# A change to a kernel

A Trainium2 kernel in Tile. Each change is traced through the code before it is run; then its result is given, and at the end why.

## The inputs

From the reference program:

~~~python
D_MODEL = 2048
BATCH = 1
SEQ = 256
DEPTH = 1
PLE_DIM = 256
N_HEADS = 16
HEAD_DIM = 128
D_ATTN = N_HEADS * HEAD_DIM
D_RNN = ((4 * D_MODEL // 3 + 255) // 256) * 256
N_RNN_BLOCKS = 16
RNN_BLOCK = D_RNN // N_RNN_BLOCKS
CONV_WIDTH = 4
LRU_C = 8.0
D_FF = ((8 * D_MODEL + 3 * 256 - 1) // (3 * 256)) * 256
Q_BLOCK = 128
EPS = 1e-6
IN_WIDTHS = (D_RNN, D_RNN, D_ATTN, D_ATTN, D_ATTN, D_MODEL, D_MODEL)
D_IN = sum(IN_WIDTHS)
IN_SPLIT_POINTS = tuple(int(v) for v in np.cumsum(IN_WIDTHS)[:-1])
kernel_name = "hybrid_rglru_stickbreaking_block"
_drawn_inputs = setup_inputs
def setup_inputs(seed: int = 0) -> dict:
    key = jax.random.key(seed)
    ks = jax.random.split(key, 24)
    f32 = jnp.float32
    def nrm(k, shape, fan_in):
        return jax.random.normal(k, shape, f32) * (fan_in ** -0.5)
    def gain(k, shape):
        return 1.0 + 0.02 * jax.random.normal(k, shape, f32)
    u = jax.random.uniform(ks[9], (DEPTH, D_RNN), f32, 0.9, 0.999)
    s = u ** (1.0 / LRU_C)
    lru_lambda = jnp.log(s) - jnp.log1p(-s)
    return {
        "x": jax.random.normal(ks[0], (BATCH, SEQ, D_MODEL), f32),
        "p": jax.random.normal(ks[1], (DEPTH, BATCH, SEQ, PLE_DIM), f32),
        "g_mix": gain(ks[2], (DEPTH, D_MODEL)),
        "w_in": nrm(ks[3], (DEPTH, D_MODEL, D_IN), D_MODEL),
        "conv_w": nrm(ks[4], (DEPTH, CONV_WIDTH, D_RNN), CONV_WIDTH),
        "conv_b": 0.02 * jax.random.normal(ks[5], (DEPTH, D_RNN), f32),
        "w_rg_a": nrm(ks[6], (DEPTH, N_RNN_BLOCKS, RNN_BLOCK, RNN_BLOCK), RNN_BLOCK),
        "b_rg_a": 0.02 * jax.random.normal(ks[7], (DEPTH, D_RNN), f32),
        "w_rg_x": nrm(ks[8], (DEPTH, N_RNN_BLOCKS, RNN_BLOCK, RNN_BLOCK), RNN_BLOCK),
        "b_rg_x": 0.02 * jax.random.normal(ks[10], (DEPTH, D_RNN), f32),
        "lru_lambda": lru_lambda,
        "q_gain": gain(ks[11], (DEPTH, HEAD_DIM)),
        "k_gain": gain(ks[12], (DEPTH, HEAD_DIM)),
        "w_rnn_out": nrm(ks[13], (DEPTH, D_RNN, D_MODEL), D_RNN),
        "w_attn_out": nrm(ks[14], (DEPTH, D_ATTN, D_MODEL), D_ATTN),
        "w_o": nrm(ks[15], (DEPTH, D_MODEL, D_MODEL), D_MODEL),
        "g_ffn": gain(ks[16], (DEPTH, D_MODEL)),
        "w_ffn_gu": nrm(ks[17], (DEPTH, D_MODEL, 2 * D_FF), D_MODEL),
        "w_ffn_down": nrm(ks[18], (DEPTH, D_FF, D_MODEL), D_FF),
        "g_ple": gain(ks[19], (DEPTH, D_MODEL)),
        "w_ple_gate": nrm(ks[20], (DEPTH, D_MODEL, D_MODEL), D_MODEL),
        "w_ple_proj": nrm(ks[21], (DEPTH, PLE_DIM, D_MODEL), PLE_DIM),
    }
def setup_inputs(seed=0):
    import zlib
    import numpy as np
    out = dict(_drawn_inputs(seed))
    spreads = {}
    factors = {'g_mix': 5.507,
     'b_rg_a': 8.0,
     'b_rg_x': 8.0,
     'q_gain': 8.0,
     'k_gain': 8.0,
     'g_ffn': 4.468,
     'g_ple': 64.0,
     'conv_b': 2.697}
    for name, (base, spread) in spreads.items():
        noise = np.random.default_rng([zlib.crc32(name.encode()), seed]).standard_normal(out[name].shape)
        drawn = base * np.exp(spread * noise) if base else spread * noise
        out[name] = __import__('jax').numpy.asarray(drawn.astype(out[name].dtype))
    for name, factor in factors.items():
        out[name] = (out[name] * factor).astype(out[name].dtype)
    return out
~~~

## The kernel

This version passes the check below.

~~~python
import math
from contextlib import ExitStack
import concourse.bass as bass
import concourse.tile as tile
from concourse import mybir
from concourse._compat import with_exitstack
F32 = mybir.dt.float32
F32R = mybir.dt.float32r
AF = mybir.ActivationFunctionType
ALU = mybir.AluOpType
P = 128
S = 256
D = 2048
DR = 2816
DA = 2048
DFF = 5632
PLE = 256
NB = 16
RB = DR // NB
HD = 128
EPS = 1e-6
KD = D // P
KR = DR // P
NPR = KR // 2
NPD = KD // 2
NHP = 8
FQ = [12, 10, 12, 10]
FQ0 = [0, 12, 22, 34]
NEG = -1e30
C_XR, C_GR, C_Q, C_K, C_V, C_GTR, C_GTA = 0, 22, 44, 60, 76, 92, 108
PC_CW, PC_CB, PC_BA, PC_BX, PC_LAM = 0, 88, 110, 132, 154
PC_GM, PC_GF, PC_GP, PC_QG, PC_KG = 176, 192, 208, 224, 225
NPC = 226
def rg_k_tiles(j):
    b0 = (P * j) // RB
    b1 = (P * j + P - 1) // RB
    k0 = (RB * b0) // P
    k1 = (RB * (b1 + 1) - 1) // P
    return list(range(k0, k1 + 1))
GATE_R_AT = {1: 0, 3: 1, 5: 2, 7: 3, 8: 4, 9: 5}
def plan():
    out = []
    def proj(c0, p):
        for e in range(2):
            m = c0 + 2 * p + e
            out.append((("in", m), [("in", k, m) for k in range(KD)]))
    def gates(p):
        t = []
        for w in ("rga", "rgx"):
            for e in range(2):
                t += [(w, k, 2 * p + e) for k in rg_k_tiles(2 * p + e)]
        if len(t) <= 16:
            out.append((("rg", p), t))
        else:
            h = len(t) // 2
            out.append((("rg", p), t[:h]))
            out.append((("rg2", p), t[h:]))
    def dense(w, m, ks, tag=0):
        out.append(((w, m, tag), [(w, k, m) for k in ks]))
    proj(C_XR, 0)
    for p in range(NPR):
        if p + 1 < NPR:
            proj(C_XR, p + 1)
        proj(C_GR, p)
        gates(p)
        if p in GATE_R_AT:
            proj(C_GTR, GATE_R_AT[p])
    for g in range(len(GATE_R_AT), NPD):
        proj(C_GTR, g)
    for m in range(KD):
        dense("ro", m, range(KR))
    for hp in range(NHP):
        proj(C_Q, hp)
        proj(C_K, hp)
        for h in range(2):
            out.append((("v", hp, h), [("in", k, C_V + 2 * hp + e)
                                       for k in range(8 * h, 8 * h + 8) for e in range(2)]))
    for p in range(4):
        proj(C_GTA, p)
    for p in range(NPD):
        dense("ao", 2 * p, range(KD))
        dense("ao", 2 * p + 1, range(KD))
        if p + 4 < NPD:
            proj(C_GTA, p + 4)
    for m in range(KD):
        dense("wo", m, range(KD))
    def gu(q):
        for f in range(FQ0[q], FQ0[q] + FQ[q], 2):
            for m in (f, f + 1, 44 + f, 45 + f):
                dense("gu", m, range(KD))
    def down(q):
        for m in range(KD):
            dense("dn", m, range(FQ0[q], FQ0[q] + FQ[q]), q)
    gu(0)
    gu(1)
    down(0)
    gu(2)
    down(1)
    gu(3)
    down(2)
    down(3)
    for p in range(NPD):
        if p % 4 == 0:
            out.append((("pp", p), [("pp", k, m) for m in range(2 * p, 2 * p + 8)
                                    for k in range(2)]))
        dense("pg", 2 * p, range(KD))
        dense("pg", 2 * p + 1, range(KD))
    return out
PLAN = plan()
def cuts_of(i, nt):
    if i == 0:
        return [0, 2, 8, nt]
    n = -(-nt // 8)
    return [round(nt * j / n) for j in range(n + 1)]
CHUNKS = []
OFFS = []
LAST = []
WTOT = 0
for _i, (_k, _t) in enumerate(PLAN):
    _c = cuts_of(_i, len(_t))
    for _a, _b in zip(_c[:-1], _c[1:]):
        CHUNKS.append((_i, _a, _b))
        OFFS.append(WTOT)
        WTOT += P * P * (_b - _a)
    LAST.append(len(CHUNKS))
class Stream:
    def __init__(self, nc, w, p32, phl, ahead_dma, ahead_split):
        self.nc, self.w = nc, w
        self.p32, self.phl = p32, phl
        self.ad, self.asp = ahead_dma, ahead_split
        self.n_dma = self.n_split = self.pos = 0
        self.raw, self.parts = {}, {}
    def dma_to(self, n):
        n = min(n, len(CHUNKS))
        while self.n_dma < n:
            j = self.n_dma
            i, a, b = CHUNKS[j]
            c = P * (b - a)
            t = self.p32.tile([P, 1024], F32, tag="w32", name=f"w32_{j}")
            src = self.w[OFFS[j]:OFFS[j] + P * c].rearrange("(p c) -> p c", p=P)
            self.nc.sync.dma_start(t[:, :c], src)
            self.raw[j] = t
            self.n_dma += 1
    def split_to(self, n):
        n = min(n, len(CHUNKS))
        self.dma_to(n)
        while self.n_split < n:
            j = self.n_split
            i, a, b = CHUNKS[j]
            t = self.raw.pop(j)
            c = P * (b - a)
            hi = self.phl.tile([P, 1024], F32R, tag="whi", name=f"whi_{j}")
            lo = self.phl.tile([P, 1024], F32R, tag="wlo", name=f"wlo_{j}")
            self.nc.scalar.activation(hi[:, :c], t[:, :c], AF.Copy)
            self.nc.vector.tensor_tensor(lo[:, :c], t[:, :c], hi[:, :c].bitcast(F32), ALU.subtract)
            res = self.parts.setdefault(i, [])
            for x in range(b - a):
                s = slice(x * P, (x + 1) * P)
                res.append((hi[:, s], lo[:, s], hi, lo, x * P))
            self.n_split += 1
    def take(self, key):
        i = self.pos
        assert PLAN[i][0] == key, (PLAN[i][0], key)
        self.pos += 1
        n = LAST[i]
        self.split_to(n)
        self.dma_to(n + self.ad)
        self.split_to(n + self.asp)
        return self.parts.pop(i)
@with_exitstack
def tile_hybrid_block(ctx: ExitStack, tc: tile.TileContext, xT: bass.AP, pT: bass.AP,
                      prm: bass.AP, w: bass.AP, out: bass.AP):
    nc = tc.nc
    cst = ctx.enter_context(tc.tile_pool(name="cst", bufs=1))
    p32 = ctx.enter_context(tc.tile_pool(name="p32", bufs=4))
    phl = ctx.enter_context(tc.tile_pool(name="phl", bufs=4))
    act = ctx.enter_context(tc.tile_pool(name="act", bufs=1))
    pps = ctx.enter_context(tc.tile_pool(name="pps", bufs=8, space=bass.MemoryType.PSUM))
    NT = {"A": (8, 1024), "B": (11, 1024), "C": (8, 512), "X": (4, 1024), "T": (13, 512)}
    cnt = [0]
    def tl(tag, dt=F32):
        cnt[0] += 1
        n, c = NT[tag]
        return act.tile([P, c], dt, tag=tag, name=f"{tag}_{cnt[0]}", bufs=n)
    def psum():
        cnt[0] += 1
        return pps.tile([P, 512], F32, tag="ps", name=f"ps_{cnt[0]}")
    def f32(ap):
        return ap.bitcast(F32)
    def tt(o, a, b, op):
        nc.vector.tensor_tensor(o, a, b, op)
    def stt(o, a, s, b, op0, op1):
        nc.vector.scalar_tensor_tensor(o, a, s, b, op0, op1)
    def actv(o, i, f, **kw):
        nc.scalar.activation(o, i, f, **kw)
    S_ = Stream(nc, w, p32, phl, 4, 2)
    def load_x(t, i):
        nc.sync.dma_start(t, xT[:, 2 * i:2 * i + 2, :].rearrange("p k s -> p (k s)"))
    prm_sb = cst.tile([P, NPC], F32, tag="prm", name="prm_sb")
    nc.scalar.dma_start(prm_sb, prm)
    xt = [tl("C") for _ in range(NPD)]
    load_x(xt[0], 0)
    S_.dma_to(1)
    load_x(xt[1], 1)
    load_x(xt[2], 2)
    S_.dma_to(2)
    for i in range(3, NPD):
        load_x(xt[i], i)
    S_.dma_to(4)
    def pc(base, j):
        return prm_sb[:, base + j:base + j + 1]
    ones = cst.tile([P, P], F32, tag="ones", name="ones")
    nc.vector.memset(ones, 1.0)
    eps_t = cst.tile([P, 1], F32, tag="eps", name="eps_t")
    nc.vector.memset(eps_t, EPS)
    one_t = cst.tile([P, 1], F32, tag="one", name="one_t")
    nc.vector.memset(one_t, 1.0)
    zero_t = cst.tile([P, 1], F32, tag="zero", name="zero_t")
    nc.vector.memset(zero_t, 0.0)
    ones_r = cst.tile([P, P], F32R, tag="onesr", name="ones_r")
    nc.vector.tensor_copy(ones_r, ones)
    tmp = tl("T")
    later_r = cst.tile([P, P], F32R, tag="laterr", name="later_r")
    nc.gpsimd.affine_select(tmp[:, :P], ones, [[-1, P]], ALU.is_gt, 0.0, base=0, channel_multiplier=1)
    nc.vector.tensor_copy(later_r, tmp[:, :P])
    ident_r = cst.tile([P, P], F32R, tag="identr", name="ident_r")
    tmp2 = tmp[:, P:2 * P]
    nc.gpsimd.affine_select(tmp2, ones, [[-1, P]], ALU.is_equal, 0.0, base=0, channel_multiplier=1)
    nc.vector.tensor_copy(ident_r, tmp2)
    zt = tl("T")
    z256 = zt[:, :256]
    nc.vector.memset(z256, 0.0)
    neg = []
    for kt in range(2):
        m = cst.tile([P, 256], F32R, tag=f"neg{kt}", name=f"neg{kt}")
        tm = zt[:, 256:] if kt else tmp[:, 256:]
        nc.gpsimd.affine_select(tm, z256, [[1, 256]], ALU.is_gt, NEG, base=-P * kt,
                                channel_multiplier=-1)
        nc.vector.tensor_copy(m, tm)
        neg.append(m)
    w1t = []
    for n in ("h", "l"):
        t = cst.tile([P, 512], F32R, tag=f"w1{n}", name=f"w1{n}")
        nc.gpsimd.memset(t.bitcast(F32), 0.0)
        w1t.append(t)
    lam = prm_sb[:, PC_LAM:PC_LAM + KR]
    sc = [cst.tile([P, KR], F32, tag=f"sc{i}", name=f"sc{i}") for i in range(6)]
    actv(sc[0], lam, AF.Abs)
    actv(sc[0], sc[0], AF.Exp, scale=-1.0)
    nc.vector.tensor_scalar(sc[1], sc[0], 2.0, None, ALU.add)
    nc.vector.reciprocal(sc[1], sc[1])
    tt(sc[0], sc[0], sc[1], ALU.mult)
    tt(sc[1], sc[0], sc[0], ALU.mult)
    nc.vector.tensor_scalar(sc[2], sc[1], 1.0 / 17.0, None, ALU.mult)
    for d in (15.0, 13.0, 11.0, 9.0, 7.0, 5.0, 3.0):
        stt(sc[2], sc[2], 1.0 / d, sc[1], ALU.add, ALU.mult)
    stt(sc[2], sc[2], 1.0, sc[0], ALU.add, ALU.mult)
    nc.vector.tensor_scalar(sc[3], lam, -1.0, 0.0, ALU.mult, ALU.max)
    stt(sc[3], sc[2], 2.0, sc[3], ALU.mult, ALU.add)
    cA = cst.tile([P, KR], F32, tag="cA", name="cA")
    cT = cst.tile([P, KR], F32, tag="cT", name="cT")
    nc.vector.tensor_scalar(cA, sc[3], -8.0, None, ALU.mult)
    nc.vector.tensor_scalar(cT, sc[3], -4.0, None, ALU.mult)
    qg = cst.tile([P, 1], F32, tag="qg", name="qg")
    nc.vector.tensor_scalar(qg, pc(PC_QG, 0), 1.0 / math.sqrt(HD), None, ALU.mult)
    def rsqrt_mean(o, ps, n):
        actv(o, ps, AF.Ln, scale=1.0 / n, bias=eps_t)
        actv(o, o, AF.Exp, scale=-0.5)
    rstd = [cst.tile([P, 256], F32, tag=f"rstd{i}", name=f"rstd{i}") for i in range(3)]
    def parts(t):
        v = t.rearrange("p (e x s) -> p e x s", e=2, x=2)
        return v[:, :, 0, :], v[:, :, 1, :]
    def pair(t):
        return t.rearrange("p (e s) -> p e s", e=2)
    def split(src, tag):
        t = tl(tag, F32R)
        hi, lo = parts(t)
        actv(hi, pair(src), AF.Copy)
        tt(lo, pair(src), f32(hi), ALU.subtract)
        return t
    def rhs(pairs, k):
        o = (k % 2) * 512
        return pairs[k // 2][:, o:o + 512]
    def mm(ps, wt, x, first, last):
        wide = lambda: nc.tensor.matmul(ps, wt[0], x, start=first, stop=last)
        low = lambda: nc.tensor.matmul(ps[:, :256], wt[1], x[:, :256], start=False, stop=False)
        if first:
            wide()
            low()
        else:
            low()
            wide()
    def mm3(o, wt, xh, xl, start, stop):
        nc.tensor.matmul(o, wt[0], xh, start=start, stop=False)
        nc.tensor.matmul(o, wt[0], xl, start=False, stop=False)
        nc.tensor.matmul(o, wt[1], xh, start=False, stop=stop)
    def evac(o, ps):
        actv(o, ps[:, 256:], AF.Copy)
        tt(o, ps[:, :256], o, ALU.add)
    def dense(keys, xs, n, mid=None):
        res = []
        for e, key in enumerate(keys):
            ps = psum()
            wt = S_.take(key)
            for k in range(n):
                mm(ps, wt[k], rhs(xs, k), k == 0, k == n - 1)
            res.append(ps)
            if e == 0 and mid is not None:
                mid()
        return res
    def dense_sum(keys, xs, n, tag, mid=None):
        t = tl(tag)
        pss = dense(keys, xs, n, mid)
        for e in range(2):
            evac(t[:, e * 256:e * 256 + 256], pss[e])
        return t
    def in_keys(c0, p):
        return [("in", c0 + 2 * p), ("in", c0 + 2 * p + 1)]
    def norm_parts(x1, acc, first, gcol, p, tag, sq=True):
        t = tl(tag, F32R)
        hi, lo = parts(t)
        for e in range(2):
            s = slice(e * 256, e * 256 + 256)
            actv(hi[:, e, :], x1[:, s], AF.Identity, scale=pc(gcol, 2 * p + e))
            stt(lo[:, e, :], x1[:, s], pc(gcol, 2 * p + e), f32(hi[:, e, :]), ALU.mult,
                ALU.subtract)
        if sq:
            norm_sq(x1, acc, first)
        return t
    def norm_sq(x1, acc, first):
        if first:
            actv(acc, x1, AF.Square)
        else:
            q = tl("T")
            actv(q, x1, AF.Square)
            tt(acc, acc, q, ALU.add)
    def norm_end(acc, r):
        pn = psum()
        for e in range(2):
            nc.tensor.matmul(pn[:, :256], ones, acc[:, e * 256:e * 256 + 256], start=(e == 0),
                             stop=(e == 1))
        rsqrt_mean(r, pn[:, :256], D)
    def scaled(t, r):
        for e in range(2):
            s = slice(e * 256, e * 256 + 256)
            tt(t[:, s], t[:, s], r, ALU.mult)
    acc0 = tl("T")
    xg = [norm_parts(xt[i], None, False, PC_GM, i, "B", False) for i in range(NPD)]
    h = []
    def norm_x():
        for i in range(NPD):
            norm_sq(xt[i], acc0, i == 0)
        norm_end(acc0, rstd[0])
    def norm_h():
        for i in range(NPD):
            for e in range(2):
                s = slice(e * 256, e * 256 + 256)
                stt(xt[i][:, s], xt[i][:, s], pc(PC_GM, 2 * i + e), rstd[0], ALU.mult, ALU.mult)
            h.append(split(xt[i], "A"))
    xc, xcs, gel, y, gtr = {}, {}, {}, [], [None] * NPD
    def from_h(c0, p, tag, early=False, mid=None):
        t = dense_sum(in_keys(c0, p), xg if early else h, KD, tag, mid)
        if early:
            scaled(t, rstd[0])
        return t
    def rnn_x(p, early=False, mid=None):
        s_ = from_h(C_XR, p, "T", early, mid)
        t = tl("T")
        for e in range(2):
            j = 2 * p + e
            o = e * 256
            actv(t[:, o:o + 256], s_[:, o:o + 256], AF.Identity, scale=pc(PC_CW, 3 * KR + j),
                 bias=pc(PC_CB, j))
            for d in range(1, 4):
                stt(t[:, o + d:o + 256], s_[:, o:o + 256 - d], pc(PC_CW, (3 - d) * KR + j),
                    t[:, o + d:o + 256], ALU.mult, ALU.add)
        xc[p] = t
        xcs[p] = split(t, "X")
    def rnn_g(p, early=False):
        g = from_h(C_GR, p, "T", early)
        actv(g, g, AF.Gelu_apprx_tanh)
        gel[p] = g
    def rnn_gates(p):
        i = S_.pos
        wts = S_.take(("rg", p))
        if PLAN[i + 1][0] == ("rg2", p):
            wts = wts + S_.take(("rg2", p))
        n = 0
        pss = []
        for _ in range(2):
            ps = psum()
            for e in range(2):
                ks = rg_k_tiles(2 * p + e)
                for x, k in enumerate(ks):
                    t = rhs(xcs, k)
                    mm3(ps[:, e * 256:e * 256 + 256], wts[n], t[:, :256], t[:, 256:], x == 0,
                        x == len(ks) - 1)
                    n += 1
            pss.append(ps)
        r, i_, a = tl("T"), tl("T"), tl("T")
        for e in range(2):
            s = slice(e * 256, e * 256 + 256)
            actv(r[:, s], pss[0][:, s], AF.Sigmoid, bias=pc(PC_BA, 2 * p + e))
        for e in range(2):
            s = slice(e * 256, e * 256 + 256)
            actv(i_[:, s], pss[1][:, s], AF.Sigmoid, bias=pc(PC_BX, 2 * p + e))
        for e in range(2):
            s = slice(e * 256, e * 256 + 256)
            actv(a[:, s], r[:, s], AF.Exp, scale=cA[:, 2 * p + e:2 * p + e + 1])
        for e in range(2):
            s = slice(e * 256, e * 256 + 256)
            actv(r[:, s], r[:, s], AF.Tanh, scale=cT[:, 2 * p + e:2 * p + e + 1])
        nc.vector.tensor_scalar(r, r, -1.0, 1e-30, ALU.mult, ALU.max)
        actv(r, r, AF.Sqrt)
        tt(i_, i_, xc[p], ALU.mult)
        stt(r, a, 1.0, r, ALU.add, ALU.mult)
        tt(i_, i_, r, ALU.mult)
        for e in range(2):
            s = slice(e * 256, e * 256 + 256)
            nc.vector.tensor_tensor_scan(r[:, s], a[:, s], i_[:, s], 0.0, ALU.mult, ALU.add)
        tt(r, r, gel[p], ALU.mult)
        y.append(split(r, "B"))
    def gate_r(g):
        t = from_h(C_GTR, g, "C")
        actv(t, t, AF.Sigmoid)
        gtr[g] = t
    rnn_x(0, True, norm_x)
    for p in range(NPR):
        if p + 1 < NPR:
            rnn_x(p + 1, p == 0, norm_h if p == 0 else None)
        rnn_g(p, p == 0)
        rnn_gates(p)
        if p in GATE_R_AT:
            gate_r(GATE_R_AT[p])
    for g in range(len(GATE_R_AT), NPD):
        gate_r(g)
    for p in range(NPD):
        t = dense_sum([("ro", 2 * p + e, 0) for e in range(2)], y, KR, "T")
        tt(gtr[p], t, gtr[p], ALU.mult)
    mix_r = gtr
    qs, ks, vs, zst, ost = {}, {}, {}, {}, []
    def qk_a(t):
        sq = tl("T")
        actv(sq, t, AF.Square)
        sh, sl = tl("T", F32R), tl("T", F32R)
        actv(sh, sq, AF.Copy)
        tt(sl, sq, f32(sh), ALU.subtract)
        return t, sh, sl
    def qk_b(st, gain):
        t, sh, sl = st
        pn = psum()
        nc.tensor.matmul(pn, ones_r, sh, start=True, stop=False)
        nc.tensor.matmul(pn, ones_r, sl, start=False, stop=True)
        r = tl("T")
        rsqrt_mean(r, pn, HD)
        stt(t, t, gain, r, ALU.mult, ALU.mult)
        return split(t, "X")
    def v_proj(hp, mid):
        pa, pb = psum(), psum()
        for hf in range(2):
            if hf:
                mid()
            wt = S_.take(("v", hp, hf))
            for x in range(8):
                k = 8 * hf + x
                _, _, hi, lo, off = wt[2 * x]
                wh, wl = hi[:, off:off + 256], lo[:, off:off + 256]
                xx = rhs(h, k)
                for t, ps in enumerate((pa, pb)):
                    xh, xl = xx[:, t * P:t * P + P], xx[:, 256 + t * P:256 + t * P + P]
                    o = ps[:, :256]
                    nc.tensor.matmul(o, xh, wh, start=(k == 0), stop=False)
                    nc.tensor.matmul(o, xh, wl, start=False, stop=False)
                    nc.tensor.matmul(o, xl, wh, start=False, stop=(k == KD - 1))
        t = tl("B", F32R)
        hi, lo = parts(t)
        for e, ps in enumerate((pa, pb)):
            actv(hi[:, e, :], ps[:, :256], AF.Copy)
            tt(lo[:, e, :], ps[:, :256], f32(hi[:, e, :]), ALU.subtract)
        vs[hp] = t
    Z3 = [P, 768]
    def z3(dt, tag):
        cnt[0] += 1
        return act.tile(Z3, dt, tag=tag, name=f"{tag}_{cnt[0]}", bufs=1)
    def halves(ps1):
        return ps1.rearrange("p (h q) -> p h q", h=2)[:, :, P:]
    def part1(t):
        return t[:, 512:].rearrange("p (h q) -> p h q", h=2)
    def att_z(hp):
        qt, kt_ = qs.pop(hp), ks.pop(hp)
        pss = []
        for kt in range(2):
            ps = psum()
            for e in range(2):
                o = ps[:, e * 256:e * 256 + 256]
                q_, k_ = rhs([qt], e), rhs([kt_], e)
                c = kt * P
                nc.tensor.matmul(o, ident_r, neg[kt], start=True, stop=False)
                mm3(o, (k_[:, c:c + P], k_[:, 256 + c:256 + c + P]), q_[:, :256], q_[:, 256:],
                    False, True)
            pss.append(ps)
        zz = [(pss[0], lambda t: t[:, :512]), (halves(pss[1]), part1)]
        e_, nk = z3(F32, "ze"), z3(F32, "znk")
        for zp, v in zz:
            actv(v(e_), zp, AF.Abs)
        actv(e_, e_, AF.Exp, scale=-1.0)
        actv(e_, e_, AF.Ln, bias=one_t)
        for zp, v in zz:
            stt(v(nk), zp, 0.0, v(e_), ALU.max, ALU.add)
        nh, nl = z3(F32R, "znh"), z3(F32R, "znl")
        actv(nh, nk, AF.Copy)
        tt(nl, nk, f32(nh), ALU.subtract)
        for zp, v in zz:
            stt(v(e_), zp, 0.0, v(e_), ALU.min, ALU.subtract)
        zst[hp] = (e_, nh, nl)
    def att_e(hp):
        ls, nh, nl = zst.pop(hp)
        p0, p1 = psum(), psum()
        nc.tensor.matmul(p0, later_r, nh[:, :512], start=True, stop=False)
        nc.tensor.matmul(p0, later_r, nl[:, :512], start=False, stop=False)
        o = halves(p0)
        nc.tensor.matmul(o, ones_r, part1(nh), start=False, stop=False)
        nc.tensor.matmul(o, ones_r, part1(nl), start=False, stop=True)
        nc.tensor.matmul(p1[:, :256], later_r, nh[:, 512:], start=True, stop=False)
        nc.tensor.matmul(p1[:, :256], later_r, nl[:, 512:], start=False, stop=True)
        tt(ls[:, :512], ls[:, :512], p0, ALU.subtract)
        tt(ls[:, 512:], ls[:, 512:], p1[:, :256], ALU.subtract)
        actv(ls, ls, AF.Exp)
        wh, wl = tl("T", F32R), tl("T", F32R)
        w1h, w1l = w1t
        actv(wh, ls[:, :512], AF.Copy)
        actv(halves(w1h), part1(ls), AF.Copy)
        tt(wl, ls[:, :512], f32(wh), ALU.subtract)
        tt(halves(w1l), part1(ls), f32(halves(w1h)), ALU.subtract)
        zst[hp] = ((wh, wl), (w1h, w1l))
    def att_o(hp):
        ws = zst.pop(hp)
        vt = vs.pop(hp)
        ps = psum()
        for e in range(2):
            o = ps[:, e * 256:e * 256 + 256]
            s = slice(e * 256, e * 256 + 256)
            for kt in range(2):
                v_ = rhs([vt], kt)
                c = e * P
                mm3(o, (v_[:, c:c + P], v_[:, 256 + c:256 + c + P]), ws[kt][0][:, s],
                    ws[kt][1][:, s], kt == 0, kt == 1)
        ost.append(split(ps, "B"))
    gta = {}
    def gate_a(g, mid=None):
        t = from_h(C_GTA, g, "T", mid=mid)
        actv(t, t, AF.Sigmoid)
        gta[g] = t
    qa, ka = {}, {}
    def norm_q(hp):
        qs[hp] = qk_b(qa.pop(hp), qg)
    def norm_k(hp):
        ks[hp] = qk_b(ka.pop(hp), pc(PC_KG, 0))
    for hp in range(NHP):
        qa[hp] = qk_a(from_h(C_Q, hp, "T", mid=(lambda: att_z(hp - 1)) if hp else None))
        ka[hp] = qk_a(from_h(C_K, hp, "T", mid=lambda: norm_q(hp)))
        if hp:
            att_e(hp - 1)
        v_proj(hp, lambda: norm_k(hp))
        if hp:
            att_o(hp - 1)
    gate_a(0, lambda: att_z(NHP - 1))
    gate_a(1)
    att_e(NHP - 1)
    gate_a(2)
    att_o(NHP - 1)
    gate_a(3)
    mix = []
    for p in range(NPD):
        t = dense_sum([("ao", 2 * p + e, 0) for e in range(2)], ost, KD, "T")
        g = gta.pop(p)
        tt(t, t, g, ALU.mult)
        tt(t, t, mix_r[p], ALU.add)
        if p + 4 < NPD:
            gate_a(p + 4)
        mix.append(split(t, "B" if p < 3 else "A"))
    def add_to(t, pss):
        for e in range(2):
            o = t[:, e * 256:e * 256 + 256]
            tt(o, pss[e][:, 256:], o, ALU.add)
            tt(o, pss[e][:, :256], o, ALU.add)
    x1, hg = [], []
    acc = tl("T")
    for p in range(NPD):
        xr = tl("C")
        load_x(xr, p)
        add_to(xr, dense([("wo", 2 * p + e, 0) for e in range(2)], mix, KD))
        x1.append(xr)
        hg.append(norm_parts(xr, acc, p == 0, PC_GF, p, "B"))
    norm_end(acc, rstd[1])
    acts = {}
    def gu(q):
        res = []
        for i, f in enumerate(range(FQ0[q], FQ0[q] + FQ[q], 2)):
            g = dense_sum([("gu", f + e, 0) for e in range(2)], hg, KD, "T")
            scaled(g, rstd[1])
            actv(g, g, AF.Silu)
            u = dense_sum([("gu", 44 + f + e, 0) for e in range(2)], hg, KD, "T")
            scaled(u, rstd[1])
            tt(u, u, g, ALU.mult)
            res.append(split(u, "A" if q % 2 == 0 or i >= 3 else "B"))
        acts[q] = res
    def down(q, last=None):
        a = acts.pop(q)
        for p in range(NPD):
            add_to(x1[p], dense([("dn", 2 * p + e, q) for e in range(2)], a, FQ[q]))
            if last is not None:
                last(p)
    gu(0)
    gu(1)
    down(0)
    gu(2)
    down(1)
    gu(3)
    down(2)
    hg3 = []
    acc2 = tl("T")
    pt = tl("T")
    nc.sync.dma_start(pt, pT.rearrange("p k s -> p (k s)"))
    pts = [split(pt, "X")]
    down(3, lambda p: hg3.append(norm_parts(x1[p], acc2, p == 0, PC_GP, p, "B")))
    norm_end(acc2, rstd[2])
    ppw = None
    for p in range(NPD):
        if p % 4 == 0:
            ppw = S_.take(("pp", p))
        pp = tl("T")
        for e in range(2):
            ps = psum()
            for k in range(2):
                mm(ps, ppw[4 * (p % 4) + 2 * e + k], rhs(pts, k), k == 0, k == 1)
            evac(pp[:, e * 256:e * 256 + 256], ps)
        for e in range(2):
            s = slice(e * 256, e * 256 + 256)
            ps = dense([("pg", 2 * p + e, 0)], hg3, KD)[0]
            t = tl("T")[:, :256]
            evac(t, ps)
            tt(t, t, rstd[2], ALU.mult)
            actv(t, t, AF.Sigmoid)
            tt(t, t, pp[:, s], ALU.mult)
            tt(t, t, x1[p][:, s], ALU.add)
            nc.sync.dma_start(out[:, 2 * p + e, :], t)
    assert S_.pos == len(PLAN)
def _pack_weights(np, mats):
    blocks = []
    for j, a, e in CHUNKS:
        tiles = PLAN[j][1][a:e]
        b = np.empty((P, len(tiles), P), np.float32)
        for i, (wn, k, m) in enumerate(tiles):
            b[:, i, :] = mats[wn][k * P:(k + 1) * P, m * P:(m + 1) * P]
        blocks.append(b.reshape(-1))
    return np.concatenate(blocks)
def kernel(x, p, g_mix, w_in, conv_w, conv_b, w_rg_a, b_rg_a, w_rg_x, b_rg_x, lru_lambda,
           q_gain, k_gain, w_rnn_out, w_attn_out, w_o, g_ffn, w_ffn_gu, w_ffn_down, g_ple,
           w_ple_gate, w_ple_proj):
    import numpy as np
    import concourse.bacc as _bacc
    import concourse.tile as _tile
    from concourse.bass_utils import run_bass_kernel_spmd as _run
    def arr(a):
        return np.asarray(a)
    def block_diag(wb):
        wb = arr(wb)[0]
        full = np.zeros((DR, DR), np.float32)
        for n in range(NB):
            full[n * RB:(n + 1) * RB, n * RB:(n + 1) * RB] = wb[n]
        return full
    mats = {"in": arr(w_in)[0], "rga": block_diag(w_rg_a), "rgx": block_diag(w_rg_x),
            "ro": arr(w_rnn_out)[0], "ao": arr(w_attn_out)[0], "wo": arr(w_o)[0],
            "gu": arr(w_ffn_gu)[0], "dn": arr(w_ffn_down)[0], "pg": arr(w_ple_gate)[0],
            "pp": arr(w_ple_proj)[0]}
    def cols(v):
        return arr(v).reshape(-1, P).T
    prm = np.concatenate(
        [cols(arr(conv_w)[0, i]) for i in range(4)]
        + [cols(conv_b), cols(b_rg_a), cols(b_rg_x), cols(lru_lambda), cols(g_mix), cols(g_ffn),
           cols(g_ple), cols(q_gain), cols(k_gain)], axis=1)
    def feat_major(a, kt):
        return np.ascontiguousarray(a.T.reshape(kt, P, S).transpose(1, 0, 2))
    ins = [("xT", feat_major(arr(x)[0], KD)), ("pT", feat_major(arr(p)[0, 0], 2)),
           ("prm", np.ascontiguousarray(prm)), ("w", _pack_weights(np, mats))]
    nc = _bacc.Bacc("TRN2", target_bir_lowering=False, num_devices=1)
    arrays, args = {}, []
    for name, a in ins:
        arrays[f"in_{name}_dram"] = a
        args.append(nc.dram_tensor(f"in_{name}_dram", a.shape, mybir.dt.from_np(a.dtype),
                                   kind="ExternalInput").ap())
    args.append(nc.dram_tensor("out_0_dram", (P, KD, S), F32, kind="ExternalOutput").ap())
    with _tile.TileContext(nc) as tc:
        tile_hybrid_block(tc, *args)
    r = _run(nc, [arrays], core_ids=[0])
    o = r.results[0]["out_0_dram"]
    return np.ascontiguousarray(o.transpose(1, 0, 2).reshape(D, S).T).reshape(1, S, D)
~~~

## The check

Each version is built for the chip and then run in the instruction-level simulator with its race detector on. The run must end, and the outputs must be finite and agree with the reference within bounds. A version can fail by a data race, a semaphore race, a deadlock, NaN or inf, wrong values, a read of memory that it has not written, or a refusal by the build. The simulator fills memory that was never written with NaN and refuses most reads of bytes that still belong to an earlier tile. Tile gives a tile its slot at its first write; tiles of one tag take their slots in the order in which the code first writes them, while other ready work may be reordered; a deadlock over slots is found when the kernel is built.

## Change 1, to the kernel above

~~~diff
--- before.py
+++ after.py
@@ -151,7 +151,7 @@
             c = P * (b - a)
             hi = self.phl.tile([P, 1024], F32R, tag="whi", name=f"whi_{j}")
             lo = self.phl.tile([P, 1024], F32R, tag="wlo", name=f"wlo_{j}")
-            self.nc.scalar.activation(hi[:, :c], t[:, :c], AF.Copy)
+            self.hi_ins = self.nc.scalar.activation(hi[:, :c], t[:, :c], AF.Copy)
             self.nc.vector.tensor_tensor(lo[:, :c], t[:, :c], hi[:, :c].bitcast(F32), ALU.subtract)
             res = self.parts.setdefault(i, [])
             for x in range(b - a):
@@ -219,6 +219,11 @@
     nc.vector.memset(zero_t, 0.0)
     ones_r = cst.tile([P, P], F32R, tag="onesr", name="ones_r")
     nc.vector.tensor_copy(ones_r, ones)
+    w1t = []
+    for n in ("h", "l"):
+        t = cst.tile([P, 512], F32R, tag=f"w1{n}", name=f"w1{n}")
+        nc.gpsimd.memset(t.bitcast(F32), 0.0)
+        w1t.append(t)
     tmp = tl("T")
     later_r = cst.tile([P, P], F32R, tag="laterr", name="later_r")
     nc.gpsimd.affine_select(tmp[:, :P], ones, [[-1, P]], ALU.is_gt, 0.0, base=0, channel_multiplier=1)
@@ -238,29 +243,6 @@
                                 channel_multiplier=-1)
         nc.vector.tensor_copy(m, tm)
         neg.append(m)
-    w1t = []
-    for n in ("h", "l"):
-        t = cst.tile([P, 512], F32R, tag=f"w1{n}", name=f"w1{n}")
-        nc.gpsimd.memset(t.bitcast(F32), 0.0)
-        w1t.append(t)
-    lam = prm_sb[:, PC_LAM:PC_LAM + KR]
-    sc = [cst.tile([P, KR], F32, tag=f"sc{i}", name=f"sc{i}") for i in range(6)]
-    actv(sc[0], lam, AF.Abs)
-    actv(sc[0], sc[0], AF.Exp, scale=-1.0)
-    nc.vector.tensor_scalar(sc[1], sc[0], 2.0, None, ALU.add)
-    nc.vector.reciprocal(sc[1], sc[1])
-    tt(sc[0], sc[0], sc[1], ALU.mult)
-    tt(sc[1], sc[0], sc[0], ALU.mult)
-    nc.vector.tensor_scalar(sc[2], sc[1], 1.0 / 17.0, None, ALU.mult)
-    for d in (15.0, 13.0, 11.0, 9.0, 7.0, 5.0, 3.0):
-        stt(sc[2], sc[2], 1.0 / d, sc[1], ALU.add, ALU.mult)
-    stt(sc[2], sc[2], 1.0, sc[0], ALU.add, ALU.mult)
-    nc.vector.tensor_scalar(sc[3], lam, -1.0, 0.0, ALU.mult, ALU.max)
-    stt(sc[3], sc[2], 2.0, sc[3], ALU.mult, ALU.add)
-    cA = cst.tile([P, KR], F32, tag="cA", name="cA")
-    cT = cst.tile([P, KR], F32, tag="cT", name="cT")
-    nc.vector.tensor_scalar(cA, sc[3], -8.0, None, ALU.mult)
-    nc.vector.tensor_scalar(cT, sc[3], -4.0, None, ALU.mult)
     qg = cst.tile([P, 1], F32, tag="qg", name="qg")
     nc.vector.tensor_scalar(qg, pc(PC_QG, 0), 1.0 / math.sqrt(HD), None, ALU.mult)
     def rsqrt_mean(o, ps, n):
@@ -308,9 +290,11 @@
             if e == 0 and mid is not None:
                 mid()
         return res
-    def dense_sum(keys, xs, n, tag, mid=None):
+    def dense_sum(keys, xs, n, tag, mid=None, post=None):
         t = tl(tag)
         pss = dense(keys, xs, n, mid)
+        if post is not None:
+            post()
         for e in range(2):
             evac(t[:, e * 256:e * 256 + 256], pss[e])
         return t
@@ -344,27 +328,54 @@
         for e in range(2):
             s = slice(e * 256, e * 256 + 256)
             tt(t[:, s], t[:, s], r, ALU.mult)
+    cA = cst.tile([P, KR], F32, tag="cA", name="cA")
+    cT = cst.tile([P, KR], F32, tag="cT", name="cT")
+    def decay_scales():
+        lam = prm_sb[:, PC_LAM:PC_LAM + KR]
+        sc = [cst.tile([P, KR], F32, tag=f"sc{i}", name=f"sc{i}") for i in range(4)]
+        actv(sc[0], lam, AF.Abs)
+        actv(sc[0], sc[0], AF.Exp, scale=-1.0)
+        nc.vector.tensor_scalar(sc[1], sc[0], 2.0, None, ALU.add)
+        nc.vector.reciprocal(sc[1], sc[1])
+        tt(sc[0], sc[0], sc[1], ALU.mult)
+        tt(sc[1], sc[0], sc[0], ALU.mult)
+        nc.vector.tensor_scalar(sc[2], sc[1], 1.0 / 17.0, None, ALU.mult)
+        for d in (15.0, 13.0, 11.0, 9.0, 7.0, 5.0, 3.0):
+            stt(sc[2], sc[2], 1.0 / d, sc[1], ALU.add, ALU.mult)
+        stt(sc[2], sc[2], 1.0, sc[0], ALU.add, ALU.mult)
+        nc.vector.tensor_scalar(sc[3], lam, -1.0, 0.0, ALU.mult, ALU.max)
+        stt(sc[3], sc[2], 2.0, sc[3], ALU.mult, ALU.add)
+        nc.vector.tensor_scalar(cA, sc[3], -8.0, None, ALU.mult)
+        nc.vector.tensor_scalar(cT, sc[3], -4.0, None, ALU.mult)
+    warm = psum()
+    for i in range(14):
+        nc.tensor.matmul(warm, ones_r, w1t[0], start=True, stop=True)
     acc0 = tl("T")
-    xg = [norm_parts(xt[i], None, False, PC_GM, i, "B", False) for i in range(NPD)]
+    xg = []
+    for i in range(NPD):
+        xg.append(norm_parts(xt[i], None, False, PC_GM, i, "B", False))
+        if i in (0, 3, NPD - 1):
+            S_.split_to(1 + (i + 1) // 4)
     h = []
     def norm_x():
-        for i in range(NPD):
-            norm_sq(xt[i], acc0, i == 0)
-        norm_end(acc0, rstd[0])
+        with tc.issue_after(S_.hi_ins.ins):
+            for i in range(NPD):
+                norm_sq(xt[i], acc0, i == 0)
+        decay_scales()
     def norm_h():
-        for i in range(NPD):
-            for e in range(2):
-                s = slice(e * 256, e * 256 + 256)
-                stt(xt[i][:, s], xt[i][:, s], pc(PC_GM, 2 * i + e), rstd[0], ALU.mult, ALU.mult)
-            h.append(split(xt[i], "A"))
+        i = len(h)
+        for e in range(2):
+            s = slice(e * 256, e * 256 + 256)
+            stt(xt[i][:, s], xt[i][:, s], pc(PC_GM, 2 * i + e), rstd[0], ALU.mult, ALU.mult)
+        h.append(split(xt[i], "A"))
     xc, xcs, gel, y, gtr = {}, {}, {}, [], [None] * NPD
-    def from_h(c0, p, tag, early=False, mid=None):
-        t = dense_sum(in_keys(c0, p), xg if early else h, KD, tag, mid)
+    def from_h(c0, p, tag, early=False, mid=None, post=None):
+        t = dense_sum(in_keys(c0, p), xg if early else h, KD, tag, mid, post)
         if early:
             scaled(t, rstd[0])
         return t
-    def rnn_x(p, early=False, mid=None):
-        s_ = from_h(C_XR, p, "T", early, mid)
+    def rnn_x(p, early=False, mid=None, post=None):
+        s_ = from_h(C_XR, p, "T", early, mid, post)
         t = tl("T")
         for e in range(2):
             j = 2 * p + e
@@ -376,8 +387,8 @@
                     t[:, o + d:o + 256], ALU.mult, ALU.add)
         xc[p] = t
         xcs[p] = split(t, "X")
-    def rnn_g(p, early=False):
-        g = from_h(C_GR, p, "T", early)
+    def rnn_g(p, early=False, mid=None):
+        g = from_h(C_GR, p, "T", early, mid)
         actv(g, g, AF.Gelu_apprx_tanh)
         gel[p] = g
     def rnn_gates(p):
@@ -424,11 +435,15 @@
         t = from_h(C_GTR, g, "C")
         actv(t, t, AF.Sigmoid)
         gtr[g] = t
-    rnn_x(0, True, norm_x)
+    rnn_x(0, True, norm_x, lambda: norm_end(acc0, rstd[0]))
     for p in range(NPR):
         if p + 1 < NPR:
-            rnn_x(p + 1, p == 0, norm_h if p == 0 else None)
-        rnn_g(p, p == 0)
+            rnn_x(p + 1, p < 2, norm_h if p < 2 else None)
+            if p < 2:
+                norm_h()
+        rnn_g(p, p < 2, norm_h if p < 2 else None)
+        if p < 2:
+            norm_h()
         rnn_gates(p)
         if p in GATE_R_AT:
             gate_r(GATE_R_AT[p])
@@ -592,12 +607,12 @@
         add_to(xr, dense([("wo", 2 * p + e, 0) for e in range(2)], mix, KD))
         x1.append(xr)
         hg.append(norm_parts(xr, acc, p == 0, PC_GF, p, "B"))
-    norm_end(acc, rstd[1])
     acts = {}
-    def gu(q):
+    def gu(q, post=None):
         res = []
         for i, f in enumerate(range(FQ0[q], FQ0[q] + FQ[q], 2)):
-            g = dense_sum([("gu", f + e, 0) for e in range(2)], hg, KD, "T")
+            g = dense_sum([("gu", f + e, 0) for e in range(2)], hg, KD, "T",
+                          None, post if i == 0 else None)
             scaled(g, rstd[1])
             actv(g, g, AF.Silu)
             u = dense_sum([("gu", 44 + f + e, 0) for e in range(2)], hg, KD, "T")
@@ -611,7 +626,7 @@
             add_to(x1[p], dense([("dn", 2 * p + e, q) for e in range(2)], a, FQ[q]))
             if last is not None:
                 last(p)
-    gu(0)
+    gu(0, lambda: norm_end(acc, rstd[1]))
     gu(1)
     down(0)
     gu(2)
@@ -624,7 +639,6 @@
     nc.sync.dma_start(pt, pT.rearrange("p k s -> p (k s)"))
     pts = [split(pt, "X")]
     down(3, lambda p: hg3.append(norm_parts(x1[p], acc2, p == 0, PC_GP, p, "B")))
-    norm_end(acc2, rstd[2])
     ppw = None
     for p in range(NPD):
         if p % 4 == 0:
@@ -639,6 +653,8 @@
             s = slice(e * 256, e * 256 + 256)
             ps = dense([("pg", 2 * p + e, 0)], hg3, KD)[0]
             t = tl("T")[:, :256]
+            if p == 0 and e == 0:
+                norm_end(acc2, rstd[2])
             evac(t, ps)
             tt(t, t, rstd[2], ALU.mult)
             actv(t, t, AF.Sigmoid)
@@ -691,7 +707,7 @@
         args.append(nc.dram_tensor(f"in_{name}_dram", a.shape, mybir.dt.from_np(a.dtype),
                                    kind="ExternalInput").ap())
     args.append(nc.dram_tensor("out_0_dram", (P, KD, S), F32, kind="ExternalOutput").ap())
-    with _tile.TileContext(nc) as tc:
+    with _tile.TileContext(nc, schedule_with_timeline_sim=True) as tc:
         tile_hybrid_block(tc, *args)
     r = _run(nc, [arrays], core_ids=[0])
     o = r.results[0]["out_0_dram"]
~~~

### Trace

1. The diff in order:
- `split_to` keeps the ScalarE instruction in `self.hi_ins`.
- The two `w1t` tiles and their memsets move ahead of `tmp`.
- The decay-scale block leaves the setup. It returns as `decay_scales()`, with four `sc` tiles instead of six and `cA`, `cT` allocated outside it.
- `dense_sum`, `from_h` and `rnn_x` gain `post`; `rnn_g` gains `mid`.
- `warm`, a PSUM tile of tag "ps", receives 14 matmuls.
- The `xg` loop calls `S_.split_to`.
- `norm_x` puts its squares under `tc.issue_after` and calls `decay_scales()`. `norm_h` handles one tile per call.
- Pairs p < 2 use the early path through `xg`.
- `norm_end` moves for `rstd[0]`, `rstd[1]` and `rstd[2]`.
- `TileContext` gains `schedule_with_timeline_sim=True`.

2. Does anything read `cA`, `cT` or an `sc` index before it exists? The formulas use `sc[0]` to `sc[3]`, so four tiles suffice. `decay_scales` runs in `norm_x`, the mid of `rnn_x(0, ...)`. The first reader is `scale=cA[:, 2 * p + e:...]` in `rnn_gates(0)`, traced after `rnn_x(0)`, `rnn_x(1)` and `rnn_g(0)`. `prm_sb` was loaded by the first DMA. The names resolve as closures, and the writes come first.

3. Who writes the operands of `nc.tensor.matmul(warm, ones_r, w1t[0], start=True, stop=True)`? `ones_r` comes from `tensor_copy`, and `w1t[0]` from a GpSimd memset of all 512 columns, both traced earlier. Shapes are [128,128] stationary, [128,512] moving, and 512 fp32 output, which is exactly one 2 KiB bank. The moving tile is F32R, written through an F32 bitcast. In `att_o`, `ws[1][0][:, s]` with e = 0 already reads columns 0 to 127 that only this memset wrote, so a reading of memset bytes as F32R exists elsewhere; the value is exactly 0.0. A check based on a tile's whole set of writers could still treat the case differently, a small residue. All 14 writes are on TensorE, and the Trainium skill's PSUM page says that matmul writes land in issue order. Each has `start=True`, so nothing accumulates. `warm` has no reader; its release follows its last writer, and the next user of that bank starts its own group.

4. Does the memset's move disturb later uses of `w1t`? `att_e` writes only `halves(w1h)` and `halves(w1l)`, columns 128 to 255 and 384 to 511. The zero columns stay zero. The WAR from the warm matmuls to `att_e` is a tracked tile dependency.

5. Early splits: i = 0 gives `split_to(1)`, i = 3 gives `split_to(2)`, i = 7 gives `split_to(3)`. `cuts_of(0, 16)` is [0, 2, 8, 16], so `LAST[0]` is 3 and chunks 0 to 2 all go into `parts[0]` in order. Three of four `whi`/`wlo` slots are held. `dma_to(4)` had already started these chunks, so no DMA moves. The first `take` finds `split_to(3)` done, then does `dma_to(7)` and `split_to(5)`.

6. Can the edge from `tc.issue_after(S_.hi_ins.ins)` close a cycle? At `norm_x`, `hi_ins` is the split of chunk 4. Its `whi` is the fifth tile, so it needs slot 0, released after the matmuls on chunk 0 (k = 0, 1 of the first key). Those need `xg[0]` and chunk 0, and neither depends on a square or on `acc0`. Its `w32_4` needs `w32_0`, released by split 0. Squares therefore wait for split 4, which waits for matmuls that wait for `xg`: a chain with no return. `norm_end` comes only as `post`, after both keys of matmuls. The edge only adds same-engine order; data waits remain.

7. Is `rstd[0]` written before its readers? `dense_sum` runs `dense`, then `post()` and the two `evac` calls; `from_h` then runs `scaled(t, rstd[0])`. `norm_end` precedes that, and `acc0` was completed in mid after e = 0. `norm_h` first runs in the mid of `rnn_x(1, ...)`, later still. PSUM holds two `pss` tiles plus `pn`: three of eight.

8. Count of `norm_h` by hand. p = 0: mid of `rnn_x(1)` i = 0, after it i = 1, mid of `rnn_g(0)` i = 2, after it i = 3. p = 1: 4, 5, 6, 7. So `h` has eight tiles before `rnn_gates(1)` and `gate_r(0)`. The first readers of `h` are `gate_r(0)` at p = 1 and `rnn_x(3)` at p = 2. No ninth call occurs, because all four calls are under p < 2. Each call overwrites `xt[i]` after `xg[i]` and its square were computed, and splits it once.

9. Slots with the longer life of `xg`. Tag "B" has 11: eight `xg`, then `y[0]` and `y[1]`, total 10. `y[2]` is the eleventh. `y[3]` takes the slot of `xg[0]`, whose last reader is `rnn_g(1)`, long traced. The last, `y[10]`, makes eleven live `y` with all `xg` gone. Tag "A" takes exactly eight `h`. Tag "C": `gtr[0]` takes the slot of `xt[0]`, last read by `norm_h` i = 0. Tag "T": the dense result is first written at `evac`, so squares take slots before it and `acc0` leaves at `norm_end`. The temporaries of `rnn_gates` do not grow, and `norm_h` uses none of "T".

10. Is the early value right for p = 1? `xg` holds x times gain in hi and lo; the sum per column s is scaled by `rstd[0]` in fp32 before the conv bias and before Gelu. The normalisation is per column, so it commutes with the matmul. The weight order in `PLAN` is untouched, because `norm_h` takes nothing from the stream.

11. `gu(0, lambda: norm_end(acc, rstd[1]))`: `post` runs only for i == 0, before `scaled(g, rstd[1])`. `acc` stays in a "T" slot a little longer, with only the new result beside it. The last place runs `norm_end(acc2, rstd[2])` at p = 0, e = 0, before `tt(t, t, rstd[2], ALU.mult)`. There `pp` and `acc2` hold "T" slots, and `t` is not yet written; 13 slots are ample. The `ps` awaiting evacuation plus `pn` make two banks. `norm_end` writes all 256 columns it reads.

12. The new `TileContext` argument changes only how the schedule is chosen as far as the printed lines show; its implementation is not printed. Dependencies come from tile accesses, and first-write order per tag is kept.

13. The forecast is a pass. The riskiest new access is the read of `w1t[0]` by the warm matmuls, covered by the memset traced before it. Next is the `issue_after` edge, which steps 5 and 6 show to be acyclic. A small chance of a build refusal over F32R or the scheduler option remains.

Verdict before the run: it passes the check (chance of passing: 88 in 100).

### Result

The version passed the check.

## Why change 1 passed

A near version read memory that it had not written, or went out of bounds:

~~~text
RuntimeError: Attempt to read data for sbuf tensor rstd0_131 (id: 33) accessed memory that's uninitialized
~~~

From that version to this one:

~~~diff
--- before.py
+++ after.py
@@ -291,7 +291,9 @@
                 mid()
         return res
-    def dense_sum(keys, xs, n, tag, mid=None):
+    def dense_sum(keys, xs, n, tag, mid=None, post=None):
         t = tl(tag)
         pss = dense(keys, xs, n, mid)
+        if post is not None:
+            post()
         for e in range(2):
             evac(t[:, e * 256:e * 256 + 256], pss[e])
@@ -368,11 +370,11 @@
         h.append(split(xt[i], "A"))
     xc, xcs, gel, y, gtr = {}, {}, {}, [], [None] * NPD
-    def from_h(c0, p, tag, early=False, mid=None):
-        t = dense_sum(in_keys(c0, p), xg if early else h, KD, tag, mid)
+    def from_h(c0, p, tag, early=False, mid=None, post=None):
+        t = dense_sum(in_keys(c0, p), xg if early else h, KD, tag, mid, post)
         if early:
             scaled(t, rstd[0])
         return t
-    def rnn_x(p, early=False, mid=None):
-        s_ = from_h(C_XR, p, "T", early, mid)
+    def rnn_x(p, early=False, mid=None, post=None):
+        s_ = from_h(C_XR, p, "T", early, mid, post)
         t = tl("T")
         for e in range(2):
@@ -434,6 +436,5 @@
         actv(t, t, AF.Sigmoid)
         gtr[g] = t
-    rnn_x(0, True, norm_x)
-    norm_end(acc0, rstd[0])
+    rnn_x(0, True, norm_x, lambda: norm_end(acc0, rstd[0]))
     for p in range(NPR):
         if p + 1 < NPR:
@@ -608,9 +609,9 @@
         hg.append(norm_parts(xr, acc, p == 0, PC_GF, p, "B"))
     acts = {}
-    def gu(q, mid=None):
+    def gu(q, post=None):
         res = []
         for i, f in enumerate(range(FQ0[q], FQ0[q] + FQ[q], 2)):
             g = dense_sum([("gu", f + e, 0) for e in range(2)], hg, KD, "T",
-                          mid if i == 0 else None)
+                          None, post if i == 0 else None)
             scaled(g, rstd[1])
             actv(g, g, AF.Silu)
~~~

The place most easily broken is the first write of `rstd[0]`. The early path ends with `scaled(t, rstd[0])` inside `from_h`, so the statistic must be traced before that call returns.

In the near version `norm_end(acc0, rstd[0])` stood on its own line after `rnn_x(0, True, norm_x)`. By then `from_h` had already traced its multiply by `rstd[0]`, a tile that nothing had written. Tile derives dependencies from the accesses it has recorded, so it could not make the read wait for a later write. The message names exactly that tile: "sbuf tensor rstd0_131 ... uninitialized".

In the passing version `lambda: norm_end(acc0, rstd[0])` travels as `post` through `rnn_x` and `from_h` to `dense_sum`. There `post()` runs after both keys' matmuls, and after `norm_x` has completed `acc0` at e == 0. It runs before the two `evac` calls, and so before `scaled`. `norm_end` writes all 256 columns of `rstd[0]`.

The original kernel was protected because `norm_end(acc0, rstd[0])` was the last line of `norm_x`, the `mid` of the same call.

The deciding rule, that a read must be traced after the write it needs, rests on the code order and the message. What a chip would return for the unwritten tile is not run.

The trace in hindsight. The forecast was right. Step 7 decided it: it placed `post()` before the `evac` calls and `scaled(t, rstd[0])`, and `acc0` before both. Step 11 made the same check for `rstd[1]` and `rstd[2]`. Recounted: chunk 4 is the fifth `whi` tile and reuses slot 0, `norm_h` runs eight times, and eight `xg` plus three `y` fill the eleven slots of "B".

The pass settles, for the build and the simulator, the doubts about the F32R reading of the memset tile (step 3), the `issue_after` cycle (step 6) and the scheduler option (step 12). Step 12 rested on an implementation that is not printed, and the residue in step 3 on a guess about a check. Nothing here settles the chip.

To carry over. When a change moves the computation of a statistic out of a callback, find the first read of its tile inside the helper being called, and check that the write is traced before that read and not merely before the helper's caller continues.
